# Two-layer gated network with three-branch mixer, split-precision matmuls and on-chip state

A Trainium2 kernel in Tile, and a series of changes to it. Each change is traced through the code, then its result is given.

The kernel runs two layers of feed-forward, three-branch mixer and gated embedding blocks over 544 tokens held in eight SBUF tiles. Products with the streamed weight blocks are formed from rounded `hi` parts and remainders `lo`, as three partial products, and `s_pair` replaces eight block products by seven. Temporaries and weights share 85 one-buffer slots, handed out by `alloc` from a first-in-first-out deque and returned by `release`; a dry run records how many slots each weight unit sees in use, and `fits` tests the look-ahead against that. Small ScalarE and VectorE steps are queued in `self.later` with a wait in ticks or in `self.bg`, and `flush` empties both. The framework derives the semaphores from the order in which the code issues accesses to each tile.

## The inputs

The reference program's inputs, by name, type and shape:

~~~text
x_prompt: float32 [1, 512, 1024]
x_sample: float32 [8, 4, 1024]
state_conv: float32 [2, 8, 2, 512]
state_pool: float32 [2, 8, 15, 512]
p_prompt: float32 [2, 1, 512, 256]
p_sample: float32 [2, 8, 4, 256]
g_ffn1: float32 [2, 1024]
w_ffn1_up: float32 [2, 1024, 5632]
w_ffn1_down: float32 [2, 2816, 1024]
g_mix: float32 [2, 1024]
w_in: float32 [2, 1024, 6144]
a_ln_g: float32 [2, 512]
a_ln_b: float32 [2, 512]
a_ws: float32 [2, 4, 128, 128]
a_bs: float32 [2, 4, 128]
a_out: float32 [2, 512, 1024]
b_conv: float32 [2, 3, 512]
b_out: float32 [2, 512, 1024]
c_w: float32 [2, 4, 128, 128]
c_scale: float32 [2, 512]
c_out: float32 [2, 512, 1024]
w_o: float32 [2, 1024, 1024]
g_ffn2: float32 [2, 1024]
w_ffn2_up: float32 [2, 1024, 5632]
w_ffn2_down: float32 [2, 2816, 1024]
g_ple: float32 [2, 1024]
w_ple_gate: float32 [2, 1024, 1024]
w_ple_proj: float32 [2, 256, 1024]
g_final: float32 [1024]
~~~

## The kernel

This version passes the check below. Parts that the changes do not touch are left out, as marked.

~~~python
from collections import deque
import numpy as np
import concourse.bass as bass
import concourse.tile as tile
from concourse import mybir
F32 = mybir.dt.float32
F32R = mybir.dt.float32r
AF = mybir.ActivationFunctionType
ALU = mybir.AluOpType
PSUM = bass.MemoryType.PSUM
P = 128
L = 2
D = 1024
KD = D // P
SEQ = 512
NS = 8
TS = 4
T = SEQ + NS * TS
HT = T // 2
DFF = 2816
NFF = DFF // P
FF_PARTS = (4, 6, 6, 6)
NPLE = 2
G = 4
EPS = 1e-6
WINS = (2, 4, 8, 16)
LB = 15
CB = 2
PCOLS = LB + SEQ
QCOLS = NS * (LB + TS)
CCOLS = CB + SEQ
UC = 512
UT = UC // P
NSLOT = 85
LOADS = 9
USE_MERGE = 57
AHEAD = 4
MAX_AHEAD = 24
EXTRA = 0, 2, 0, 2, 0, 2, 2, 0
N_PLAIN = 4
RMS_AT = 7, 14
V_TICKS = 9
RMS_AT0 = 8, 1
LAST_AT = 12, 26
TOK0 = T - P
GN_FFN1, GN_MIX, GN_FFN2, GN_PLE = range(4)
PB_GF = L * 4 * KD
PB_CS = PB_GF + KD
PB_CW = PB_CS + L * G
PB_IC = PB_CW + L * 3 * G
PB_N = PB_IC + LB
SI_C = G * NS * CB
SI_N = SI_C + G * NS * LB
SO_CP = 0
SO_CS = SO_CP + G * CB
SO_CN = SO_CS + G * NS * CB
SO_PP = 0
SO_PS = SO_PP + G * LB
SO_PN = SO_PS + G * NS * LB
Z_U, Z_V, Z_B, Z_C, Z_XB, Z_XC, Z_G = 0, 4, 8, 12, 16, 20, 24
PRODUCTS = (("W21", "B11"), ("R2", "T3"), ("R3", "T2"), ("W22", "B21"), ("R1", "T1"), ("W12", "T4"), ("R4", "B22"))
N_WEIGHTS = L * (2 * (D * 2 * DFF + DFF * D) + D * 48 * P + 3 * SEQ * D + G * P * P + 2 * D * D + NPLE * P * D)
def _places(seq):
    places = []
    off = 0
    for i, (kind, spec) in enumerate(seq):
        if kind == "P" or spec[0] == 0:
            u0 = i
            at, off = off, off + P * UC * (1 if kind == "P" else 4)
        places.append((at, u0))
    assert off == N_WEIGHTS
    return places
class Null:
    def __getattr__(self, name):
        return self
    def __call__(self, *a, **k):
        return self
    def __getitem__(self, i):
        return self
NULL = Null()
class Inputs:
    def __init__(self, gain):
        self.gain = gain
        self.sets, self.tiles, self.sl, self.zs, self.fs = [], [], [], [], []
class Kern:
    def __init__(self, nc, ins, outs, sb, pp, plan=None):
        self.nc, self.ins, self.outs = nc, ins, outs
        self.sb = sb
        self.dry = plan is None
        self.seq, self.use = ([], [0]) if self.dry else plan
        self.used = 0
        self.held = ()
        self.keep = False
        self.extra = 0
        self.names = 0
        self.free = deque(range(NSLOT))
        self.owner = {}
        self.x = [self.mk([P, T], f"x{i}") for i in range(KD)]
        self.ps = [pp.tile([P, 2, 512], F32, tag=f"ps{i}", name=f"ps{i}") for i in range(4)]
# ... lines 100 to 124 left out
    def mk(self, shape, name, dt=F32):
        return self.sb.tile(shape, dt, tag=name, name=name)
    def slot(self, dt=F32, shape=(P, T)):
        self.used += 1
        if self.dry:
            self.use[-1] = max(self.use[-1], self.used)
            return NULL, 0
        return self.alloc(dt, shape)
    def alloc(self, dt, shape=(P, T)):
        i = self.free.popleft()
        self.names += 1
        return self.sb.tile(list(shape), dt, tag=f"s{i}", name=f"s{i}_{self.names}"), i
    def drop(self, *slots):
        self.used -= len(slots)
        if not self.dry:
            self.release(slots)
    def release(self, slots):
        self.free.extend(s[1] for s in slots)
    def bank(self, n=2):
        t = [self.ps[(self.psi + i) % 4] for i in range(n)]
        self.psi += n
        return t
    def tick(self):
# ... lines 148 to 153 left out
        while self.bg and self.bg_credit > 0:
            self.bg_credit -= 1
            self.bg.popleft()()
    def background(self, fs, ticks):
        self.bg.extend(fs)
        self.bg_ticks = ticks
        self.bg_credit = 0
    def flush(self):
        while self.bg or self.later:
            while self.bg:
                self.bg.popleft()()
            self.tick()
    def weight(self, u):
        kind, spec = self.seq[u]
        return (PRODUCTS[spec[0]][0] if kind == "S" else ""), *self.places[u]
    def new_raw(self, w, u0, readers):
        t = self.alloc(F32)
        self.raw[w, u0] = [t, readers]
        return t[0][:, :UC]
    def read_raw(self, w, u0):
        return self.raw[w, u0][0][0][:, :UC]
    def done_raw(self, w, u0):
        r = self.raw[w, u0]
        r[1] -= 1
        if r[1] == 0:
            self.release((r[0],))
            del self.raw[w, u0]
    def load(self, u):
        w, at, u0 = self.weight(u)
        dma = self.nc.sync.dma_start
        def src(i=0, n=1):
            return self.ins["wts"][at:at + P * UC * n].rearrange("(p c) -> p c", c=UC * n)[:, i * UC:(i + 1) * UC]
        if w == "":
# ... lines 187 to 195 left out
    def split_add(self, u):
        w, _, u0 = self.weight(u)
        if w in ("R3", "R4"):
            a, b = ("R1", "W21") if w == "R3" else ("R3", "W22")
            self.nc.vector.tensor_add(self.new_raw(w, u0, 2 if w == "R3" else 1), self.read_raw(a, u0), self.read_raw(b, u0))
            self.done_raw(a, u0)
            self.done_raw(b, u0)
    def split_hi(self, u):
        w, _, u0 = self.weight(u)
        self.ops[u] = a, b = self.alloc(F32R), self.alloc(F32R)
        self.nc.scalar.activation(a[0][:, :UC], self.read_raw(w, u0), AF.Copy)
    def split_lo(self, u):
        w, _, u0 = self.weight(u)
        hi, lo = (t[0][:, :UC] for t in self.ops[u])
        self.nc.vector.tensor_sub(lo, self.read_raw(w, u0), hi.bitcast(F32))
        self.done_raw(w, u0)
    def stage(self, i):
        u = self.n_st[i]
        if i and self.n_st[i - 1] <= u:
            self.stage(i - 1)
        (self.load, self.split_add, self.split_hi, self.split_lo)[i](u)
        self.n_st[i] += 1
    def unit(self, entry):
# ... lines 219 to 233 left out
        pair = self.ops.pop(self.u)
        self.held = () if self.keep else pair
        return tuple(t[0][:, :UC] for t in pair)
    def fits(self, v):
        return all(self.use[t + 1] + 2 * (v - t + 1) + LOADS + 4 <= NSLOT for t in range(self.u, min(v + 1, len(self.seq))))
    def take(self, name, l, k, m, n=1):
        if self.left == 0:
            entry = ["P", []] if self.dry else self.seq[self.u + 1]
            self.cur = self.unit(entry)
            self.tick()
            self.left = UT
        assert n <= self.left
        o = UT - self.left
        self.left -= n
        if self.dry:
            self.seq[-1][1].extend((name, l, k, m + i) for i in range(n))
        hi, lo = self.cur
        return hi[:, o * P:(o + n) * P], lo[:, o * P:(o + n) * P]
    def mm3(self, ps, w, xs, first, last):
        wh, wl = w
        xh, xl = xs
        for i, (a, b) in enumerate(((wl, xh), (wh, xh), (wh, xl))):
            for h in range(2):
                bh = b[h] if isinstance(b, tuple) else b[:, h * HT:(h + 1) * HT]
                self.nc.tensor.matmul(ps[:, h, :HT], a, bh,
                                      start=first and i == 0, stop=last and i == 2)
    def gemm(self, outs, kouter=False, hooks=()):
        pst = self.bank(len(outs))
        hooks = dict(hooks)
        n = 0
        if kouter:
            order = [(k, i) for k in range(len(outs[0][3])) for i in range(len(outs))]
        else:
            order = [(k, i) for i, o in enumerate(outs) for k in range(len(o[3]))]
        for k, i in order:
            name, l, m, xs, k0 = outs[i]
            self.mm3(pst[i], self.take(name, l, k0 + k, m), xs[k], k == 0, k == len(xs) - 1)
            n += 1
            if n in hooks:
                hooks[n]()
        return pst
    def mm_s(self, ps, w, xs, q, first, last, go_on=False):
        wh, wl = (a[:, q * P:(q + 1) * P] for a in w)
        xh, xl = xs
        for i, (a, b) in enumerate(((wl, xh), (wh, xh), (wh, xl))):
            self.nc.tensor.matmul(ps, a, b, start=first and i == 0, stop=last and i == 2, skip_group_check=go_on)
    def s_unit(self, i, name, l, m1, m2):
        assert self.left == 0
        return self.unit(("S", (i, name, l, m1, m2)))
    @staticmethod
    def pv(ps):
        return ps[:, :, :HT]
    @staticmethod
    def v2(ap):
        return ap.rearrange("p (h c) -> p h c", h=2)
    def split_to(self, src, hi, lo, scale=None):
        nc = self.nc
        if scale is None:
            nc.scalar.activation(hi, src, AF.Copy)
            nc.vector.tensor_sub(lo, src, hi.bitcast(F32))
        else:
            nc.scalar.activation(hi, src, AF.Copy, scale=scale)
            nc.vector.scalar_tensor_tensor(lo, src, scale, hi.bitcast(F32), op0=ALU.mult, op1=ALU.subtract)
    def rpair(self):
        return self.slot(F32R), self.slot(F32R)
    def split_new(self, src, scale=None):
        a, b = self.rpair()
        hi, lo = a[0][:, :], b[0][:, :]
        self.split_to(src, hi, lo, scale)
        return (hi, lo), (a, b)
    def split_later(self, t_, aps, sls, wait=0):
        nc = self.nc
        a, b = self.rpair()
        hi, lo, src = a[0][:, :], b[0][:, :], t_[0][:, :]
        aps.append((hi, lo))
        sls.extend((a, b))
        def first():
            nc.scalar.activation(hi, src, AF.Copy)
        def fin():
            nc.vector.tensor_sub(lo, src, hi.bitcast(F32))
            self.drop(t_)
        if wait:
            self.later.append((wait, first))
        else:
            first()
        self.later.append((wait + 1, fin))
    def gain(self, l, which, m):
        o = (l * 4 + which) * KD + m
        return self.par[:, o:o + 1]
    def sumsq(self, m):
        nc = self.nc
        if m == 0:
            nc.scalar.activation(self.acc[:, :], self.x[m][:, :], AF.Square)
        else:
            s = self.slot()
            nc.scalar.activation(s[0][:, :], self.x[m][:, :], AF.Square)
            nc.vector.tensor_add(self.acc[:, :], self.acc[:, :], s[0][:, :])
            self.drop(s)
    def next_in(self, nxt, ms):
        if nxt.fs:
            for i in ms:
                if i % 2:
                    fs = nxt.fs[i // 2]
                    fs[0]()
                    fs[1]()
                    self.later += [(1 + n, f) for n, f in enumerate(fs[2:])]
        else:
            for i in ms:
                ap, sl = self.split_new(self.x[i][:, :], nxt.gain(i))
                nxt.tiles.append(ap)
                nxt.sl.extend(sl)
        for i in ms:
            self.sumsq(i)
    def s_inputs(self, gain, full):
# ... lines 348 to 351 left out
        def steps(q):
            st = {}
            sets.append({})
            def load():
                st["e"] = [self.slot() for _ in range(2)]
                for i in range(2):
                    m = 2 * q + i
                    e, x = st["e"][i][0][:, :], self.x[m][:, :]
                    if full:
                        nc.vector.scalar_tensor_tensor(e, x, gain(m), self.rstd[:, :], op0=ALU.mult, op1=ALU.mult)
                    else:
                        nc.scalar.activation(e, x, AF.Copy, scale=gain(m))
            def own(hi, lo=None):
                sl.extend((hi, lo) if lo else (hi,))
                return hi[0], (lo or hi)[0]
            def hi_b():
# ... lines 368 to 370 left out
                if full:
                    st["b"] = [(E1[:, :], a[0][:, :], a[1][:, :], g1)]
                    tiles.append((a[0][:, :], a[1][:, :]))
                else:
                    z = self.slot(F32R)
                    zs.append(z)
                    z = z[0]
                    st["b"] = [(E1[:, h1], a[0][:, h1], a[1][:, h1], g1), (E1[:, h2], z[:, h1], z[:, h2], g1)]
                    tiles.append(((a[0][:, h1], z[:, h1]), (a[1][:, h1], z[:, h2])))
                st["b"].append((E2[:, :], b[0][:, :], b[1][:, :], g2))
                tiles.append((b[0][:, :], b[1][:, :]))
                for src, hi, lo, g in st["b"]:
                    nc.scalar.activation(hi, src, AF.Copy, scale=g)
                st["a"] = a
                for n, t, h in (("B11", a, h1), ("B21", b, h1), ("B22", b, h2)):
                    sets[q][n] = (t[0][:, h], t[1][:, h])
            def lo_b():
                for src, hi, lo, g in st["b"]:
                    if full:
                        nc.vector.tensor_sub(lo, src, hi.bitcast(F32))
                    else:
                        nc.vector.scalar_tensor_tensor(lo, src, g, hi.bitcast(F32), op0=ALU.mult, op1=ALU.subtract)
            def sums():
                A, E = (e[0] for e in st["e"])
                st["t"] = self.slot()
                B = st["t"][0]
# ... lines 397 to 401 left out
            def hi_t():
                A, B = st["e"][0][0], st["t"][0]
# ... lines 404 to 415 left out
            def lo_t():
                for src, hi, lo in st["h"]:
                    nc.vector.tensor_sub(lo, src, hi.bitcast(F32))
                self.drop(st["e"][0], st["t"])
# ... lines 420 to 424 left out
    @staticmethod
    def skew(fs, lo, hi):
        n = len(fs)
        return [fs[d - i + lo][i] for d in range(n + hi - lo) for i in range(lo, hi) if 0 <= d - i + lo < n]
    def tok0(self, i):
        return i * P if i < 4 else TOK0
    def inv_sqrt(self, v, s, r, t):
        nc = self.nc
        nc.scalar.activation(s, v, AF.Sqrt)
        nc.vector.reciprocal(r, s)
        nc.vector.tensor_mul(t, r, r)
        nc.vector.tensor_mul(t, t, v)
        nc.vector.tensor_scalar(t, t, -0.5, 1.5, op0=ALU.mult, op1=ALU.add)
        nc.vector.tensor_mul(r, r, t)
    def tok(self, i):
        return slice(i * P, min((i + 1) * P, T))
# ... lines 441 to 452 left out
    def rms_bc(self, ps, i0=0, i1=5):
# ... lines 454 to 462 left out
        self.drop(self.diag)
    def rms_hooks(self, then=None):
        st = {}
        start, self.start = self.start, False
        def first():
            st["ps"], = self.bank(1)
            self.rms_sum(st["ps"][:, 0, :])
            if start:
                self.later.append((RMS_AT0[1], second))
        def second():
            self.rms_bc(st["ps"])
            if then:
                self.background(*then)
        if start:
            self.later.append((RMS_AT0[0], first))
            return ()
        return tuple(zip(RMS_AT, (first, second)))
    def scaled(self, ps):
        t = self.slot()
        self.nc.vector.tensor_mul(self.v2(t[0][:, :]), self.pv(ps), self.v2(self.rstd[:, :]))
        return t
    def ring_bank(self):
        n = self.psi
        self.psi += 1
        return self.ps[n % 4][:, n // 4 % 2, :]
    def s_pair(self, name, l, m1, m2, sets, s1, s2, last=None):
        nc = self.nc
        h1, h2 = slice(0, HT), slice(HT, T)
        a, b = s1[0], s2[0]
        X, Y, Z, V = (self.ring_bank()[:, :HT] for _ in range(4))
        self.psi += 1
        bank = {"W21": X, "R2": Y, "R3": X, "W22": Z, "R1": X, "W12": V, "R4": X}
        for i, (w, x) in enumerate(PRODUCTS):
            bk = bank[w]
            wt = self.s_unit(i, name, l, m1, m2)
            new = w in ("W21", "R2", "W22", "W12")
            for q, xs in enumerate(sets):
                self.mm_s(bk, wt, xs[x], q, new and q == 0, q == len(sets) - 1, not new)
            if w == "W21":
                nc.scalar.activation(b[:, h1], X, AF.Copy)
            elif w == "R3":
                nc.scalar.activation(a[:, h2], X, AF.Copy)
                nc.vector.tensor_sub(a[:, h1], Y, a[:, h2])
            elif w == "W22":
                nc.vector.tensor_add(b[:, h1], Z, b[:, h1])
            elif w == "R1":
                nc.scalar.activation(b[:, h2], X, AF.Copy)
                nc.vector.tensor_sub(a[:, h2], Y, b[:, h2])
            elif w == "W12":
                nc.vector.tensor_add(a[:, h1], V, a[:, h1])
            elif w == "R4":
                if last:
                    last(b[:, h2], X)
                else:
                    nc.scalar.activation(b[:, h2], X, AF.Copy)
            self.tick()
    def ff_group(self, up, l, j, inp, first, plain, hs, hsl):
        nc = self.nc
        t_, o_ = self.slot(), self.slot()
# ... lines 522 to 526 left out
        def dz():
            nc.scalar.activation(t[:, :], t[:, :], AF.Silu)
        def d1():
            nc.vector.tensor_mul(o[:, :], o[:, :], t[:, :])
        def d2():
            nc.scalar.activation(hi, o[:, :], AF.Copy)
        def d3():
            nc.vector.tensor_sub(lo, o[:, :], hi.bitcast(F32))
            self.drop(t_, o_)
        def d0():
            nc.vector.tensor_mul(t[:, :], t[:, :], self.rstd[:, :])
        def dr():
            nc.vector.tensor_mul(o[:, :], o[:, :], self.rstd[:, :])
# ... lines 540 to 544 left out
            def s0():
                nc.scalar.activation(self.v2(t[:, :]), self.pv(pg), AF.Copy)
                nc.scalar.activation(self.v2(o[:, :]), self.pv(pu), AF.Copy)
            def e0():
                nc.vector.tensor_mul(self.v2(t[:, :]), self.pv(pg), self.v2(self.rstd[:, :]))
            def e1():
                nc.vector.tensor_mul(self.v2(o[:, :]), self.pv(pu), self.v2(t[:, :]))
# ... lines 552 to 561 left out
        self.later += [(1 + i, f) for i, f in enumerate(fin) if f]
    def ffn(self, l, which, inp, nxt, tail=None):
        nc = self.nc
        up, dn = f"w_ffn{which}_up", f"w_ffn{which}_down"
        plain = N_PLAIN if self.start else 1
        def down(m, hs, hsl, j0, last=False):
            pst = self.gemm([(dn, l, m, hs, j0), (dn, l, m + 1, hs, j0)], kouter=last and m == 0)
            for i in range(2):
                xm = self.v2(self.x[m + i][:, :])
                nc.vector.scalar_tensor_tensor(xm, self.pv(pst[i]), 0.5, xm, op0=ALU.mult, op1=ALU.add)
            if last:
                self.next_in(nxt, (m, m + 1))
                if m == 0 and tail:
                    tail()
            if m == KD - 2:
# ... lines 577 to 579 left out
        for n in FF_PARTS:
            hs, hsl = [], []
            items = len(todo)
            for i in range(n):
                j = j0 + i
                self.extra = EXTRA[0] if j < plain else EXTRA[7]
                if j == plain:
                    self.flush()
                    self.drop(*inp.zs)
                self.ff_group(up, l, j, inp, j == 0, j < plain, hs, hsl)
                while len(todo) > items * (n - 1 - i) // n:
                    down(*todo.popleft())
            todo.extend((m, hs, hsl, j0) for m in range(0, KD, 2))
            j0 += n
        self.flush()
        self.drop(*inp.sl)
        self.extra = EXTRA[1]
        while todo:
            down(*todo.popleft(), last=True)
    def layer_consts(self, l):
        nc = self.nc
        q = nc.gpsimd
        nc.sync.dma_start(out=self.wst[:, :, :], in_=self.ins["wst"][l])
        nc.sync.dma_start(out=self.wsd[:, :, :], in_=self.ins["wsd"][l])
        q.affine_select(self.wst[:, :, :], self.wst[:, :, :], pattern=[[0, G], [1, P]],
                        compare_op=ALU.is_ge, fill=0.0, base=0, channel_multiplier=-1)
        q.affine_select(self.wsd[:, :, :], self.wsd[:, :, :], pattern=[[0, G], [1, NS * TS]],
                        compare_op=ALU.is_ge, fill=0.0, base=P - NS * TS, channel_multiplier=-1)
        wsd4 = self.wsd[:, :, :].rearrange("p g (n t) -> p g n t", t=TS)
        q.affine_select(wsd4, wsd4, pattern=[[0, G], [-TS, NS], [0, TS]],
                        compare_op=ALU.is_ge, fill=0.0, base=-(P - NS * TS), channel_multiplier=1)
    @staticmethod
    def nt(ap, t):
        return ap.rearrange("p (n t) -> p n t", t=t)
    def to_seq(self, ps, buf, sbuf, lb):
        nc = self.nc
        r = self.rstd
        n1 = SEQ - HT
        sv = self.nt(sbuf, lb + TS)
        parts = ((buf[:, lb:lb + HT], ps[:, 0, :HT], r[:, :HT]),
                 (buf[:, lb + HT:lb + SEQ], ps[:, 1, :n1], r[:, HT:SEQ]),
                 (sv[:, :, lb:], self.nt(ps[:, 1, n1:HT], TS), self.nt(r[:, SEQ:], TS)))
        for o, i, f in parts:
            nc.vector.tensor_mul(o, i, f)
        return sv
    def mix(self, l, inp, nxt):
        nc = self.nc
# ... lines 627 to 630 left out
        sets, xr, sl = full.sets, full.tiles, full.sl
        steps = self.skew(full.fs, 0, 3) + self.skew(full.fs, 3, 6)
        def W(z):
            return ("w_in", l, z, xg, 0)
        def pair(z1, z2, f=None):
            s1, s2 = self.slot(), self.slot()
            self.s_pair("w_in", l, z1, z2, sets, s1, s2, (lambda out, ps: nc.scalar.activation(out, ps, f)) if f else None)
            if f:
                nc.scalar.activation(s2[0][:, :HT], s2[0][:, :HT], f)
                self.later.append((1, lambda: nc.scalar.activation(s1[0][:, :], s1[0][:, :], f)))
            return s1, s2
        yb, yb_s, conv = [], [], {}
        def conv_in(j, c_, x_, z_=None):
            c, x = c_[0], x_[0]
            sv = self.nt(self.cst[:, :], CB + TS)
            xp, xs_ = (z_[0][:, :SEQ], self.nt(z_[0][:, SEQ:T], TS)) if z_ else (x[:, CB:CCOLS], sv[:, :, CB:])
            ys = self.nt(c[:, SEQ:T], TS)
            conv[j] = c_
            def tap(k):
                return self.par[:, PB_CW + (l * 3 + k) * G + j:PB_CW + (l * 3 + k) * G + j + 1]
            def product():
                nc.vector.memset(x[:, :CB], 0.0)
                nc.vector.tensor_mul(x[:, CB:CCOLS], xp, c[:, :SEQ])
                nc.vector.tensor_mul(sv[:, :, CB:], xs_, self.nt(c[:, SEQ:T], TS))
                if z_:
                    self.drop(z_)
            def first_tap():
                nc.scalar.activation(c[:, :SEQ], x[:, 0:SEQ], AF.Copy, scale=tap(0))
                nc.scalar.activation(ys, sv[:, :, 0:TS], AF.Copy, scale=tap(0))
                nc.scalar.activation(self.cso[:, SO_CP + j * CB:SO_CP + (j + 1) * CB], x[:, CCOLS - CB:CCOLS], AF.Copy)
                o = SO_CS + j * NS * CB
                nc.scalar.activation(self.nt(self.cso[:, o:o + NS * CB], CB), sv[:, :, TS:], AF.Copy)
            def other_taps():
                for k in (1, 2):
                    nc.vector.scalar_tensor_tensor(c[:, :SEQ], x[:, k:k + SEQ], tap(k), c[:, :SEQ], op0=ALU.mult, op1=ALU.add)
                    nc.vector.scalar_tensor_tensor(ys, sv[:, :, k:k + TS], tap(k), ys, op0=ALU.mult, op1=ALU.add)
                self.drop(x_)
            product()
            self.later += [(1, first_tap), (2, other_taps)]
        def conv_state(j):
            sv = self.nt(self.cst[:, :], CB + TS)
            o = j * NS * CB
            nc.scalar.activation(sv[:, :, :CB], self.nt(st_in[0][:, o:o + NS * CB], CB), AF.Copy)
        def conv_x(j, ps):
            x_ = self.slot()
            self.to_seq(ps, x_[0], self.cst[:, :], CB)
            conv_state(j)
            return x_
        def gate_b(j, b_):
            b = b_[0]
            nc.vector.tensor_mul(b[:, :], b[:, :], conv[j][0][:, :])
            self.drop(conv.pop(j))
            self.split_later(b_, yb, yb_s, 1)
        self.extra = EXTRA[2]
        pc, px = self.gemm([W(Z_C), W(Z_XB)], kouter=True, hooks=self.rms_hooks(then=(steps, V_TICKS)))
        conv_in(0, self.scaled(pc), conv_x(0, px))
        def row(name):
            t = self.slot()
            nc.gpsimd.dma_start(out=t[0][:, :SEQ], in_=self.ins[name][l:l + 1, :].partition_broadcast(P))
            return t
        rows = [row("a_ln_g"), row("a_ln_b")]
        vslots = [self.ps[(self.psi + i) % 4] for i in (0, 3, 1)]
        self.psi += 2
        vb = [vslots[i // 2][:, i % 2, :] for i in range(5)]
        self.extra = EXTRA[3]
        vs = [self.slot() for _ in range(5)]
        vt = [s[0] for s in vs]
        mv = self.mv
        def v_in(i):
            nc.scalar.activation(vt[i][:, :SEQ], vb[i], AF.Gelu_apprx_tanh, scale=self.cols[:, 16 + i:17 + i])
        def v_sums(i):
            nc.vector.bn_stats(mv[:, i, 2:8], vt[i][:, :SEQ])
            nc.vector.bn_aggr(mv[:, i, 0:2], mv[:, i, 2:8])
        def v_stat():
            cv = mv[:, :, 2]
            nc.vector.tensor_scalar_add(cv, mv[:, :, 1], EPS)
            self.inv_sqrt(cv, mv[:, :, 3], mv[:, :, 4], mv[:, :, 5])
        def v_norm(i):
            t = vt[i][:, :SEQ]
            nc.vector.tensor_scalar(t, t, mv[:, i, 0:1], mv[:, i, 4:5], op0=ALU.subtract, op1=ALU.mult)
            nc.vector.tensor_mul(t, t, rows[0][0][:, :SEQ])
        def v_bias(i):
            t = vt[i][:, :SEQ]
            nc.vector.tensor_add(t, t, rows[1][0][:, :SEQ])
            if i == 4:
                nc.gpsimd.dma_start(out=self.outs["cv"][l], in_=vt[4][P - NS * TS:, :SEQ])
                self.drop(rows[0], rows[1])
        def v_mm(k, w, i):
            wh, wl = w
            xh, xl = xg[k]
            t0 = self.tok0(i)
            for q, (a, b) in enumerate(((xh, wl), (xh, wh), (xl, wh))):
                nc.tensor.matmul(vb[i], a[:, t0:t0 + P], b, start=(k == 0 and q == 0), stop=(k == KD - 1 and q == 2))
        for k in range(KD - 1):
            w = self.take("w_in", l, k, Z_V, 4)
            for i in range(5):
                v_mm(k, w, i)
        w = self.take("w_in", l, KD - 1, Z_V, 4)
        for i in (0, 2, 4, 1, 3):
            v_mm(KD - 1, w, i)
            v_in(i)
        while self.bg:
            self.bg.popleft()()
        self.drop(*xs)
        for j in range(1, G):
            c_, z_ = pair(Z_C + j, Z_XB + j)
            conv_state(j)
            conv_in(j, c_, self.slot(), z_)
        for j in range(0, G, 2):
            for i, b_ in enumerate(pair(Z_B + j, Z_B + j + 1)):
                gate_b(j + i, b_)
        macc, merged, merged_s = [], [], []
        def merge(m):
            a, b = self.rpair()
            hi, lo, src = a[0][:, :], b[0][:, :], macc[m][0][:, :]
            merged.append((hi, lo))
            merged_s.extend((a, b))
            def fin():
                nc.vector.tensor_sub(lo, src, hi.bitcast(F32))
                self.drop(macc[m])
            self.later += [(1, lambda: nc.scalar.activation(hi, src, AF.Copy)), (2, fin)]
        def gates(br, m):
            return pair(Z_G + br * KD + m, Z_G + br * KD + m + 1, AF.Sigmoid)
        def branch_out(br, m, ts, ys, wn):
            for i, t_ in enumerate(ts):
                t = t_[0]
                py, = self.gemm([(wn, l, m + i, ys, 0)])
                nc.vector.tensor_mul(self.v2(t[:, :]), self.pv(py), self.v2(t[:, :]))
                if len(macc) < KD:
                    macc.append(t_)
                    continue
                mc = macc[m + i][0]
                nc.vector.tensor_add(mc[:, :], mc[:, :], t[:, :])
                self.drop(t_)
                if br == 2 and self.used < USE_MERGE and len(merged) == m + i:
                    merge(m + i)
        def conv_done():
            nc.gpsimd.dma_start(out=self.outs["co"][l], in_=self.cso[:, :])
        pooled, pooled_s = {}, {}
        st_po = self.slot()
        po = st_po[0]
        def pool_in(j, z_, st):
            st["sl"] = [self.slot() for _ in range(4)]
            buf, sm = st["sl"][0][0], st["sl"][3][0]
            nc.vector.memset(buf[:, :LB], 0.0)
            sv = st["sv"] = self.nt(sm[:, :QCOLS], LB + TS)
            nc.scalar.activation(buf[:, LB:PCOLS], z_[0][:, :SEQ], AF.Copy)
            nc.scalar.activation(sv[:, :, LB:], self.nt(z_[0][:, SEQ:T], TS), AF.Copy)
            self.drop(z_)
            o = SI_C + j * NS * LB
            nc.scalar.activation(sv[:, :, :LB], self.nt(st_in[0][:, o:o + NS * LB], LB), AF.Copy)
            nc.scalar.activation(po[:, SO_PP + j * LB:SO_PP + (j + 1) * LB], buf[:, PCOLS - LB:PCOLS], AF.Copy)
            o = SO_PS + j * NS * LB
            nc.scalar.activation(self.nt(po[:, o:o + NS * LB], LB), sv[:, :, TS:], AF.Copy)
        def pool_steps(j, z_):
            win = WINS[j]
            st = {}
            def begin():
                pool_in(j, z_, st)
                buf, ta, tb, sm = (t[0] for t in st["sl"])
                st["cur"] = buf, sm[:, :QCOLS], 1
                st["tmp"] = [(ta, sm[:, QCOLS:2 * QCOLS]), (tb, sm[:, 2 * QCOLS:3 * QCOLS])]
            def double():
                cur, scur, w = st["cur"]
                nx, snx = st["tmp"][0]
                st["tmp"].reverse()
                nc.vector.tensor_add(nx[:, 2 * w - 1:PCOLS], cur[:, 2 * w - 1:PCOLS], cur[:, w - 1:PCOLS - w])
                nc.vector.tensor_add(snx[:, 2 * w - 1:QCOLS], scur[:, 2 * w - 1:QCOLS], scur[:, w - 1:QCOLS - w])
                st["cur"] = nx, snx, 2 * w
            def mean():
                cur, scur, _ = st["cur"]
                buf, out = st["sl"][0][0], st["tmp"][0][0]
                cs = self.nt(scur, LB + TS)
                nc.vector.scalar_tensor_tensor(out[:, :SEQ], cur[:, LB:PCOLS], 1.0 / win, buf[:, LB:PCOLS],
                                               op0=ALU.mult, op1=ALU.subtract)
                nc.vector.scalar_tensor_tensor(self.nt(out[:, SEQ:T], TS), cs[:, :, LB:], 1.0 / win,
                                               st["sv"][:, :, LB:], op0=ALU.mult, op1=ALU.subtract)
                h = win - 1
                nc.vector.tensor_mul(out[:, :h], cur[:, LB:LB + h], self.par[:, PB_IC:PB_IC + h])
                nc.vector.tensor_sub(out[:, :h], out[:, :h], buf[:, LB:LB + h])
                st["o"] = next(t for t in st["sl"] if t[0] is out)
                self.drop(*(t for t in st["sl"] if t is not st["o"]))
            return [begin] + [double] * (win.bit_length() - 1) + [mean, lambda: None, lambda: pool_out(j, st)]
        def pool_out(j, st):
            pooled[j], pooled_s[j] = [], []
            self.split_later(st["o"], pooled[j], pooled_s[j])
            if len(pooled) == G:
                nc.gpsimd.dma_start(out=self.outs["po"][l], in_=po[:, :SO_PN])
                self.drop(st_po, st_in)
        yc, yc_s = [], []
        def c_mix():
            for i, j in enumerate(reversed(range(G))):
                pc, = self.gemm([("c_w", l, 0, pooled[j], j)])
                t_ = self.slot()
                o = PB_CS + l * G + j
                nc.vector.tensor_scalar_mul(self.v2(t_[0][:, :]), self.pv(pc), self.par[:, o:o + 1])
                self.drop(*pooled_s[j])
                self.split_later(t_, yc, yc_s, 1 + i)
            yc.reverse()
        def pool_pair(j):
            z1, z2 = pair(Z_XC + j, Z_XC + j + 1)
            return pool_steps(j + 1, z2) + pool_steps(j, z1)
        self.flush()
        self.background([lambda i=i: v_sums(i) for i in range(5)] + [v_stat] + [lambda i=i, f=f: f(i) for i in range(5) for f in (v_norm, v_bias)], 30)
        self.extra = EXTRA[4]
        for m in range(0, KD, 2):
            branch_out(1, m, gates(1, m), yb, "b_out")
            if m == 0:
                conv_done()
        self.drop(*yb_s)
        us = []
        def u_in(j):
            us.extend(pair(Z_U + j, Z_U + j + 1, AF.Gelu_apprx_tanh))
        ya, ya_s = [], []
        def spatial(g):
            pm, = self.bank(1)
            gc = slice(g * P, (g + 1) * P)
            for n in range(4):
                nc.tensor.matmul(pm[:, 0, n * P:(n + 1) * P], vt[n][:, gc], self.wst[:, g, :], start=True, stop=True)
            s0 = P - NS * TS
            nc.tensor.matmul(pm[:, 1, :NS * TS], vt[4][s0:, gc], self.wsd[s0:, g, :], start=True, stop=True)
            t_ = self.slot()
            t = t_[0]
            bs = rows[0][0][:, gc]
            nc.vector.tensor_add(self.nt(t[:, :SEQ], P), self.nt(pm[:, 0, :], P), bs.unsqueeze(1).to_broadcast([P, 4, P]))
            nc.vector.tensor_add(self.nt(t[:, SEQ:T], TS), self.nt(pm[:, 1, :NS * TS], TS),
                                 bs[:, :TS].unsqueeze(1).to_broadcast([P, NS, TS]))
            nc.vector.tensor_mul(t[:, :], t[:, :], us[g][0][:, :])
            self.drop(us[g])
            self.split_later(t_, ya, ya_s, 2 + g % 2)
            if g == G - 1:
                self.drop(rows[0], *vs)
                if l + 1 < L:
                    self.layer_consts(l + 1)
        self.flush()
        rows[:] = [row("a_bs")]
        for g in range(0, G, 2):
            u_in(g)
            self.flush()
            spatial(g)
            spatial(g + 1)
        ts = gates(0, 0)
        for m in range(0, KD, 2):
            nx = gates(0, m + 2) if m + 2 < KD else None
            branch_out(0, m, ts, ya, "a_out")
            ts = nx
            if m == 0:
                self.background(pool_pair(2), 18)
            if m == 4:
                self.background(pool_pair(0), 8)
        self.drop(*ya_s)
        ts = gates(2, 0)
        self.flush()
        c_mix()
        for m in range(0, KD, 2):
            nx = gates(2, m + 2) if m + 2 < KD else None
            branch_out(2, m, ts, yc, "c_out")
            ts = nx
        self.drop(*yc_s)
        self.drop(*sl)
        for m in range(len(merged), KD):
            merge(m)
        self.flush()
        self.extra = EXTRA[5]
        for m in range(0, KD, 2):
            pst = self.gemm([("w_o", l, m, merged, 0), ("w_o", l, m + 1, merged, 0)], kouter=(m == 0))
            for i in range(2):
                xm = self.x[m + i]
                nc.vector.tensor_add(self.v2(xm[:, :]), self.pv(pst[i]), self.v2(xm[:, :]))
            self.next_in(nxt, (m, m + 1))
        self.drop(*merged_s)
    def ple_inputs(self, l):
        nc = self.nc
        self.pp_in = ([], [])
        for k in range(NPLE):
            t = self.slot()
            nc.gpsimd.dma_start(out=t[0][:, :], in_=self.ins["pT"][l, k])
            ap, sl = self.split_new(t[0][:, :])
            self.pp_in[0].append(ap)
            self.pp_in[1].extend(sl)
            self.drop(t)
    def ple(self, l, inp, nxt):
# ... lines 913 to 915 left out
        def gate(m, ps):
            t_ = self.scaled(ps)
            nc.scalar.activation(t_[0][:, :], t_[0][:, :], AF.Sigmoid)
            return t_
        def proj(m, t_):
            py, = self.gemm([("w_ple_proj", l, m, pp, 0)])
            t = t_[0]
            nc.vector.tensor_mul(self.v2(t[:, :]), self.pv(py), self.v2(t[:, :]))
            nc.vector.tensor_add(self.x[m][:, :], self.x[m][:, :], t[:, :])
            self.drop(t_)
            self.next_in(nxt, (m,))
        def W(m):
            return ("w_ple_gate", l, m, xg, 0)
        self.extra = EXTRA[6]
        p0, p1 = self.gemm([W(0), W(1)], kouter=True, hooks=self.rms_hooks())
        p2, = self.gemm([W(2)])
        self.flush()
        ts = [gate(m, ps) for m, ps in ((0, p0), (1, p1), (2, p2))]
        for m in range(3):
            proj(m, ts[m])
        for m in range(3, KD):
            ps, = self.gemm([W(m)])
            proj(m, gate(m, ps))
        self.drop(*xs)
        self.drop(*pp_s)
    def ple_last(self, l, inp):
        nc = self.nc
        xg = inp.tiles
        pp, _ = self.pp_in
        self.extra = EXTRA[6]
        self.keep = True
        wg, wp, ts = {}, {}, {}
        parts = ((0, 2), (2, 5))
        rms = {}
        def span(h):
            return slice(parts[h][0] * P, min(parts[h][1] * P, T))
        def mm(ps, w, xs, c, first, last):
            for i, (a, b) in enumerate(((w[1], xs[0]), (w[0], xs[0]), (w[0], xs[1]))):
                nc.tensor.matmul(ps, a, b[:, c], start=first and i == 0, stop=last and i == 2)
        def acc_mm(h, store, name, m, xs):
            pst, = self.bank(1)
# ... lines 957 to 962 left out
            return ps
        def gate(h, m, ps=None):
            c = span(h)
            if ps is None:
                ps = acc_mm(h, wg, "w_ple_gate", m, xg)
            t_ = ts[h, m] = self.slot()
            t = t_[0][:, c]
            nc.vector.tensor_mul(t, ps, self.rstd[:, c])
            nc.scalar.activation(t, t, AF.Sigmoid)
# ... lines 972 to 984 left out
        def norm_sum(h):
            rms[h], = self.bank(1)
            self.rms_sum(rms[h][:, 0, :], *parts[h])
        def norm_bc(h):
            self.rms_bc(rms[h], *parts[h])
        def out(h, m):
            c = span(h)
            t = self.slot()
            nc.vector.scalar_tensor_tensor(t[0][:, c], self.x[m][:, c], self.par[:, PB_GF + m:PB_GF + m + 1],
                                           self.rstd[:, c], op0=ALU.mult, op1=ALU.mult)
            (nc.scalar if m % 2 else nc.sync).dma_start(out=self.outs["yT"][m][:, c], in_=t[0][:, c])
            self.drop(t)
# ... lines 997 to 1034 left out
        def gain(l, which):
            return lambda m: self.gain(l, which, m)
# ... lines 1037 to 1060 left out
def _plan():
    k = Kern(NULL, NULL, NULL, NULL, NULL)
    k.run()
    return k.seq, k.use
def _layout(inputs, seq):
    a = {k: np.asarray(v) for k, v in inputs.items()}
    f32 = np.float32
    def block(name, l, k, m):
        if name == "c_w":
            return a[name][l, k + m]
        return a[name][l, k * P:(k + 1) * P, m * P:(m + 1) * P]
# ... lines 1072 to 1087 left out
    par = np.concatenate([
# ... lines 1089 to 1092 left out
        np.tile((1.0 / np.arange(1, LB + 1)).astype(f32), (P, 1)),
# ... lines 1094 to 1098 left out
    wsd = np.tile(ws[:, :, :TS, :TS].transpose(0, 3, 1, 2), (1, P // TS, 1, NS))
# ... lines 1100 to 1105 left out
_IN = {
# ... lines 1107 to 1109 left out
_OUT = {"yT": (KD, P, T), "co": (L, P, SO_CN), "po": (L, P, SO_PN), "cv": (L, NS * TS, SEQ)}
def kernel(**inputs):
# ... lines 1112 to 1115 left out
    ins = {n: nc.dram_tensor(f"in_{n}", s, F32, kind="ExternalInput").ap() for n, s in _IN.items()}
    outs = {n: nc.dram_tensor(f"out_{n}", s, F32, kind="ExternalOutput").ap() for n, s in _OUT.items()}
    with tile.TileContext(nc) as tc:
        with tc.tile_pool(name="sb", bufs=1) as sb, tc.tile_pool(name="pp", bufs=1, space=PSUM) as pp:
# ... lines 1120 to 1125 left out
    def state(st, o, b, t):
        s = st[:, :, o:o + G * b * t].reshape(L, P, G, b, t)
        return np.ascontiguousarray(s.transpose(0, 3, 4, 2, 1)).reshape(L, b, t, G * P)
# ... lines 1129 to 1135 left out
~~~

## The check

Each version is built for the chip and then run in the instruction-level simulator with its race detector on. The run must end, and the outputs must be finite and agree with the reference within bounds. A version can fail by a data race (a PSUM bank conflict among them), a semaphore race, a deadlock, NaN or inf, wrong values, a read of memory that it has not written, or a refusal by the build. The simulator fills memory that was never written with NaN and refuses most reads of bytes that still belong to an earlier tile. Tile gives a tile its slot at its first write; tiles of one tag take their slots in the order in which the code first writes them, while other ready work may be reordered; a deadlock over slots is found when the kernel is built.

## Change 1, to the kernel above

~~~diff
--- before.py
+++ after.py
@@ -312,6 +312,9 @@
         def fin():
             nc.vector.tensor_sub(lo, src, hi.bitcast(F32))
             self.drop(t_)
+        if wait is None:
+            first()
+            return fin
         if wait:
             self.later.append((wait, first))
         else:
@@ -819,19 +822,23 @@
                 self.drop(st_po, st_in)
         yc, yc_s = [], []
         def c_mix():
-            for i, j in enumerate(reversed(range(G))):
+            fin = None
+            for j in reversed(range(G)):
                 pc, = self.gemm([("c_w", l, 0, pooled[j], j)])
                 t_ = self.slot()
                 o = PB_CS + l * G + j
                 nc.vector.tensor_scalar_mul(self.v2(t_[0][:, :]), self.pv(pc), self.par[:, o:o + 1])
                 self.drop(*pooled_s[j])
-                self.split_later(t_, yc, yc_s, 1 + i)
+                if fin:
+                    fin()
+                fin = self.split_later(t_, yc, yc_s, None)
+            fin()
             yc.reverse()
         def pool_pair(j):
             z1, z2 = pair(Z_XC + j, Z_XC + j + 1)
             return pool_steps(j + 1, z2) + pool_steps(j, z1)
         self.flush()
-        self.background([lambda i=i: v_sums(i) for i in range(5)] + [v_stat] + [lambda i=i, f=f: f(i) for i in range(5) for f in (v_norm, v_bias)], 30)
+        self.background([v_stat] + [lambda i=i, f=f: f(i) for i in range(5) for f in (v_norm, v_bias)], 18)
         self.extra = EXTRA[4]
         for m in range(0, KD, 2):
             branch_out(1, m, gates(1, m), yb, "b_out")
~~~

The change lets `split_later` return its `fin` when `wait` is None, has `c_mix` call each `fin` one group later, and removes the `v_sums` calls from the background list. Two things are to be checked: whether every `yc` pair has its `lo` written before `t_` is dropped and `c_out` reads it, and whether `mv[:, i, 0:2]` is written for all five `i` before `v_stat` reads it.

With `wait` None, `split_later` calls `first()`, which writes `hi`, and returns `fin`, which writes `lo` by `tensor_sub` and only then calls `self.drop(t_)`. `c_mix` calls one group's `fin` after the next group's `tensor_scalar_mul`, and the fourth after the loop, so all eight halves are issued before `yc.reverse()`. The loop runs 3, 2, 1, 0, so the reversal puts group 0 first, and the `c_out` products follow `c_mix()`. This place holds.

Columns 0:2 of each row come from `nc.vector.bn_aggr(mv[:, i, 0:2], mv[:, i, 2:8])`, which stands in `v_sums`. `v_sums` is local to `mix`, and its one caller was the list entry that the change deletes. `v_in` ends after its Gelu.

The background list now begins with `v_stat`, whose first instruction, `nc.vector.tensor_scalar_add(cv, mv[:, :, 1], EPS)`, reads column 1 and writes column 2. `inv_sqrt` fills columns 3, 4 and 5. In layer 0 column 1 of `mv` is therefore read for all five rows without its variance ever having been written.

Verdict: it reads memory that it has not written, or goes out of bounds.

Result: the version read memory that it had not written, or went out of bounds.

~~~text
RuntimeError: Attempt to read data for sbuf tensor mv_83 (id: 22) accessed memory that's uninitialized
~~~

## Change 2, to the kernel above

~~~diff
--- before.py
+++ after.py
@@ -33,7 +33,7 @@
 UT = UC // P
 NSLOT = 85
 LOADS = 9
-USE_MERGE = 57
+USE_MERGE = 51
 AHEAD = 4
 MAX_AHEAD = 24
 EXTRA = 0, 2, 0, 2, 0, 2, 2, 0
@@ -312,6 +312,9 @@
         def fin():
             nc.vector.tensor_sub(lo, src, hi.bitcast(F32))
             self.drop(t_)
+        if wait is None:
+            first()
+            return fin
         if wait:
             self.later.append((wait, first))
         else:
@@ -698,7 +701,6 @@
         mv = self.mv
         def v_in(i):
             nc.scalar.activation(vt[i][:, :SEQ], vb[i], AF.Gelu_apprx_tanh, scale=self.cols[:, 16 + i:17 + i])
-        def v_sums(i):
             nc.vector.bn_stats(mv[:, i, 2:8], vt[i][:, :SEQ])
             nc.vector.bn_aggr(mv[:, i, 0:2], mv[:, i, 2:8])
         def v_stat():
@@ -819,19 +821,22 @@
                 self.drop(st_po, st_in)
         yc, yc_s = [], []
         def c_mix():
-            for i, j in enumerate(reversed(range(G))):
+            fin = None
+            for j in range(G):
                 pc, = self.gemm([("c_w", l, 0, pooled[j], j)])
                 t_ = self.slot()
                 o = PB_CS + l * G + j
                 nc.vector.tensor_scalar_mul(self.v2(t_[0][:, :]), self.pv(pc), self.par[:, o:o + 1])
                 self.drop(*pooled_s[j])
-                self.split_later(t_, yc, yc_s, 1 + i)
-            yc.reverse()
+                if fin:
+                    fin()
+                fin = self.split_later(t_, yc, yc_s, None)
+            fin()
         def pool_pair(j):
             z1, z2 = pair(Z_XC + j, Z_XC + j + 1)
             return pool_steps(j + 1, z2) + pool_steps(j, z1)
         self.flush()
-        self.background([lambda i=i: v_sums(i) for i in range(5)] + [v_stat] + [lambda i=i, f=f: f(i) for i in range(5) for f in (v_norm, v_bias)], 30)
+        self.background([v_stat] + [lambda i=i, f=f: f(i) for i in range(5) for f in (v_norm, v_bias)], 18)
         self.extra = EXTRA[4]
         for m in range(0, KD, 2):
             branch_out(1, m, gates(1, m), yb, "b_out")
@@ -857,18 +862,18 @@
                                  bs[:, :TS].unsqueeze(1).to_broadcast([P, NS, TS]))
             nc.vector.tensor_mul(t[:, :], t[:, :], us[g][0][:, :])
             self.drop(us[g])
-            self.split_later(t_, ya, ya_s, 2 + g % 2)
+            self.split_later(t_, ya, ya_s, 1 + g)
             if g == G - 1:
                 self.drop(rows[0], *vs)
                 if l + 1 < L:
                     self.layer_consts(l + 1)
         self.flush()
         rows[:] = [row("a_bs")]
-        for g in range(0, G, 2):
-            u_in(g)
-            self.flush()
+        u_in(0)
+        u_in(2)
+        self.flush()
+        for g in range(G):
             spatial(g)
-            spatial(g + 1)
         ts = gates(0, 0)
         for m in range(0, KD, 2):
             nx = gates(0, m + 2) if m + 2 < KD else None
@@ -877,7 +882,7 @@
             if m == 0:
                 self.background(pool_pair(2), 18)
             if m == 4:
-                self.background(pool_pair(0), 8)
+                self.background(pool_pair(0), 14)
         self.drop(*ya_s)
         ts = gates(2, 0)
         self.flush()
~~~

The change moves the `bn_stats` work into `v_in`, runs `c_mix` in ascending order with directly called `fin`s, runs both `u_in` calls before all `spatial` calls, and retunes several constants. Two things are to be checked: whether `yc[k]` holds the group that row block `k` of `c_out` expects, and whether the four `us` slots held together leave enough of `NSLOT` for the weight loads.

`split_later` appends a pair to `yc` when it is called. The loop is now `for j in range(G)` without a reversal, so the pairs stand as groups 0, 1, 2, 3. In `gemm`, step `k` multiplies `self.take(name, l, k0 + k, m)`, with `k0` 0, by `xs[k]`, so row block `k` of `c_out` meets group `k`. Every `fin` is called inside `c_mix`, the last by the closing `fin()`, ahead of the first `c_out` product.

In the dry run `slot` raises `self.use[-1]` to `self.used`, so the four `us` slots are in the plan that `fits` tests against `NSLOT`. Each `spatial` takes one `t_`, drops one `us` and takes two split slots: 4 `us` become 4 `t_` plus 8 `ya`, 12 in all. The pairwise order reaches 10, so the cost is two slots, one `hi` and `lo` pair of look-ahead. `self.flush()` after `u_in(2)` issues the queued Gelu before `self.drop(us[g])`, so no `us` slot is released with an access still queued.

`v_in` now fills `mv` for 0, 2, 4, 1, 3, all before `v_stat`.

Verdict: it passes the check.

Result: the version passed the check.

## Change 3, to the kernel above

~~~diff
--- before.py
+++ after.py
@@ -312,6 +312,9 @@
         def fin():
             nc.vector.tensor_sub(lo, src, hi.bitcast(F32))
             self.drop(t_)
+        if wait is None:
+            first()
+            return fin
         if wait:
             self.later.append((wait, first))
         else:
@@ -698,7 +701,6 @@
         mv = self.mv
         def v_in(i):
             nc.scalar.activation(vt[i][:, :SEQ], vb[i], AF.Gelu_apprx_tanh, scale=self.cols[:, 16 + i:17 + i])
-        def v_sums(i):
             nc.vector.bn_stats(mv[:, i, 2:8], vt[i][:, :SEQ])
             nc.vector.bn_aggr(mv[:, i, 0:2], mv[:, i, 2:8])
         def v_stat():
@@ -819,19 +821,23 @@
                 self.drop(st_po, st_in)
         yc, yc_s = [], []
         def c_mix():
-            for i, j in enumerate(reversed(range(G))):
+            fin = None
+            for j in reversed(range(G)):
                 pc, = self.gemm([("c_w", l, 0, pooled[j], j)])
                 t_ = self.slot()
                 o = PB_CS + l * G + j
                 nc.vector.tensor_scalar_mul(self.v2(t_[0][:, :]), self.pv(pc), self.par[:, o:o + 1])
                 self.drop(*pooled_s[j])
-                self.split_later(t_, yc, yc_s, 1 + i)
+                if fin:
+                    fin()
+                fin = self.split_later(t_, yc, yc_s, None)
+            fin()
             yc.reverse()
         def pool_pair(j):
             z1, z2 = pair(Z_XC + j, Z_XC + j + 1)
             return pool_steps(j + 1, z2) + pool_steps(j, z1)
         self.flush()
-        self.background([lambda i=i: v_sums(i) for i in range(5)] + [v_stat] + [lambda i=i, f=f: f(i) for i in range(5) for f in (v_norm, v_bias)], 30)
+        self.background([v_stat] + [lambda i=i, f=f: f(i) for i in range(5) for f in (v_norm, v_bias)], 18)
         self.extra = EXTRA[4]
         for m in range(0, KD, 2):
             branch_out(1, m, gates(1, m), yb, "b_out")
~~~

The change moves the `bn_stats` and `bn_aggr` calls from the background list into `v_in`, and has `c_mix` call each `fin` returned by `split_later` one group later. Two things are to be checked: whether `mv` holds the statistics of all five tiles before `v_stat` reads them, and whether each `yc` pair has both `hi` and `lo` written before `t_` is dropped and `c_out` reads them.

`v_in(i)` now issues the Gelu into `vt[i]`, then `nc.vector.bn_stats(mv[:, i, 2:8], vt[i][:, :SEQ])`, then the `bn_aggr` into `mv[:, i, 0:2]`. Its caller is `for i in (0, 2, 4, 1, 3):`, which names each of the five tiles once. `v_stat` enters the background list only after that loop, and `self.bg.popleft()` takes it ahead of every `v_norm`. It reads column 1 and overwrites columns 2 to 5, whose raw statistics `bn_aggr` has already consumed. All five rows are written before the read, in code order on tracked tiles.

For `c_mix`, `wait` None makes `split_later` call `first()` at once and hand back `fin`. The loop calls the previous `fin` after the next group's `tensor_scalar_mul`, and `fin()` after the loop covers the fourth: four `first` calls and four `fin` calls. Each `fin` issues `tensor_sub` into `lo` before `self.drop(t_)`, so `t_` is free only after its last read. The loop runs 3 to 0 and `yc.reverse()` restores 0 to 3. The first `c_out` product comes after `c_mix()` returns, so both halves of every pair stand.

Verdict: it passes the check.

Result: the version passed the check.

## Change 4, on top of change 3

~~~diff
--- before.py
+++ after.py
@@ -828,10 +828,7 @@
                 o = PB_CS + l * G + j
                 nc.vector.tensor_scalar_mul(self.v2(t_[0][:, :]), self.pv(pc), self.par[:, o:o + 1])
                 self.drop(*pooled_s[j])
-                if fin:
-                    fin()
-                fin = self.split_later(t_, yc, yc_s, None)
-            fin()
+                self.split_later(t_, yc, yc_s, 1 + i)
             yc.reverse()
         def pool_pair(j):
             z1, z2 = pair(Z_XC + j, Z_XC + j + 1)
~~~

The change has `c_mix` queue its splits through `split_later` with wait `1 + i` again, while the loop header stays `for j in reversed(range(G))`. Two things are to be checked: whether `i` is bound to a usable wait whenever `c_mix` runs, and whether the queued `first` and `fin` of every `yc` pair are issued before the first `c_out` product reads that pair.

Nothing inside `c_mix` assigns `i` any more, so the name refers to the variable of the enclosing `mix`. The last statement of `mix` that binds it before `c_mix()` is `for i, b_ in enumerate(pair(Z_B + j, Z_B + j + 1)):`, which leaves 1. The list comprehension in the `background` call and the loop in `branch_out` have an `i` of their own, and `for i in range(2):` of the `w_o` part comes later. All four splits therefore get wait 2, and the leftover `fin = None` is unused.

The four `c_w` blocks fill one unit of `UT` 4, and its tick falls in the first `take`, before any split is queued. Four `first` entries then wait 2 ticks and four `fin` entries wait 3, so `hi` precedes `lo`, and `self.drop(t_)` follows in `fin`.

`nx = gates(2, m + 2)` comes next, and its `s_pair` calls `self.tick()` after each of seven products. Seven covers three, so all eight halves are issued before `branch_out(2, m, ts, yc, "c_out")` reads them. The reversed loop and `yc.reverse()` leave group 0 first.

Verdict: it passes the check.

Result: the version passed the check.

## Change 5, on top of change 2

~~~diff
--- before.py
+++ after.py
@@ -647,29 +647,27 @@
             c, x = c_[0], x_[0]
             sv = self.nt(self.cst[:, :], CB + TS)
             xp, xs_ = (z_[0][:, :SEQ], self.nt(z_[0][:, SEQ:T], TS)) if z_ else (x[:, CB:CCOLS], sv[:, :, CB:])
+            nc.vector.memset(x[:, :CB], 0.0)
+            nc.vector.tensor_mul(x[:, CB:CCOLS], xp, c[:, :SEQ])
+            nc.vector.tensor_mul(sv[:, :, CB:], xs_, self.nt(c[:, SEQ:T], TS))
+            if z_:
+                self.drop(z_)
+            o = j * NS * CB
+            nc.scalar.activation(self.cso[:, SO_CP + j * CB:SO_CP + (j + 1) * CB], x[:, CCOLS - CB:CCOLS], AF.Copy)
+            o = SO_CS + j * NS * CB
+            nc.scalar.activation(self.nt(self.cso[:, o:o + NS * CB], CB), sv[:, :, TS:], AF.Copy)
             ys = self.nt(c[:, SEQ:T], TS)
+            for k in range(3):
+                o = PB_CW + (l * 3 + k) * G + j
+                wk = self.par[:, o:o + 1]
+                if k == 0:
+                    nc.scalar.activation(c[:, :SEQ], x[:, 0:SEQ], AF.Copy, scale=wk)
+                    nc.scalar.activation(ys, sv[:, :, 0:TS], AF.Copy, scale=wk)
+                else:
+                    nc.vector.scalar_tensor_tensor(c[:, :SEQ], x[:, k:k + SEQ], wk, c[:, :SEQ], op0=ALU.mult, op1=ALU.add)
+                    nc.vector.scalar_tensor_tensor(ys, sv[:, :, k:k + TS], wk, ys, op0=ALU.mult, op1=ALU.add)
+            self.drop(x_)
             conv[j] = c_
-            def tap(k):
-                return self.par[:, PB_CW + (l * 3 + k) * G + j:PB_CW + (l * 3 + k) * G + j + 1]
-            def product():
-                nc.vector.memset(x[:, :CB], 0.0)
-                nc.vector.tensor_mul(x[:, CB:CCOLS], xp, c[:, :SEQ])
-                nc.vector.tensor_mul(sv[:, :, CB:], xs_, self.nt(c[:, SEQ:T], TS))
-                if z_:
-                    self.drop(z_)
-            def first_tap():
-                nc.scalar.activation(c[:, :SEQ], x[:, 0:SEQ], AF.Copy, scale=tap(0))
-                nc.scalar.activation(ys, sv[:, :, 0:TS], AF.Copy, scale=tap(0))
-                nc.scalar.activation(self.cso[:, SO_CP + j * CB:SO_CP + (j + 1) * CB], x[:, CCOLS - CB:CCOLS], AF.Copy)
-                o = SO_CS + j * NS * CB
-                nc.scalar.activation(self.nt(self.cso[:, o:o + NS * CB], CB), sv[:, :, TS:], AF.Copy)
-            def other_taps():
-                for k in (1, 2):
-                    nc.vector.scalar_tensor_tensor(c[:, :SEQ], x[:, k:k + SEQ], tap(k), c[:, :SEQ], op0=ALU.mult, op1=ALU.add)
-                    nc.vector.scalar_tensor_tensor(ys, sv[:, :, k:k + TS], tap(k), ys, op0=ALU.mult, op1=ALU.add)
-                self.drop(x_)
-            product()
-            self.later += [(1, first_tap), (2, other_taps)]
         def conv_state(j):
             sv = self.nt(self.cst[:, :], CB + TS)
             o = j * NS * CB
@@ -683,7 +681,7 @@
             b = b_[0]
             nc.vector.tensor_mul(b[:, :], b[:, :], conv[j][0][:, :])
             self.drop(conv.pop(j))
-            self.split_later(b_, yb, yb_s, 1)
+            self.split_later(b_, yb, yb_s)
         self.extra = EXTRA[2]
         pc, px = self.gemm([W(Z_C), W(Z_XB)], kouter=True, hooks=self.rms_hooks(then=(steps, V_TICKS)))
         conv_in(0, self.scaled(pc), conv_x(0, px))
@@ -728,7 +726,7 @@
             for i in range(5):
                 v_mm(k, w, i)
         w = self.take("w_in", l, KD - 1, Z_V, 4)
-        for i in (0, 2, 4, 1, 3):
+        for i in range(5):
             v_mm(KD - 1, w, i)
             v_in(i)
         while self.bg:
~~~

The change issues all of `conv_in` at once instead of through `self.later`, splits `gate_b`'s result without a wait, and finishes the `vb` tiles in ascending order. Two things are to be checked: whether the products in `x` and `self.cst` are formed before tap 0 overwrites `c`, and whether each `vb[i]` has its last accumulating matmul before `v_in(i)` reads it.

`conv_in` now issues the `memset` of `x[:, :CB]`, then both products: `xp` times `c[:, :SEQ]` into `x[:, CB:CCOLS]`, and `xs_` times the tail of `c` into `sv[:, :, CB:]`. The tap with `k == 0` comes after them and is the first writer of `c` here, reading `x` and `sv`. Taps 1 and 2 add into `c`, and `self.drop(x_)` follows the last read. `conv_state(j)` is called before `conv_in`, so the two history columns of `sv` are present too. The two `cso` copies read `x` and `sv`, which no tap changes.

For `vb`, `v_mm(KD - 1, w, i)` issues the products with `k == KD - 1`, the last carrying `stop`, and `v_in(i)` stands on the next line. Each `vb[i]` is 512 fp32 columns, one whole bank. The Trainium skill's PSUM page says the clear of a starting matmul covers the bank of its output only, so the five sums, in five banks, leave each other intact in any order.

`gate_b` writes `hi` at once and queues `fin`; the `self.flush()` ahead of branch 1 issues every `fin` still queued before `yb` is read.

Verdict: it passes the check.

Result: the version passed the check.

## Change 6, on top of change 4

~~~diff
--- before.py
+++ after.py
@@ -701,6 +701,7 @@
         mv = self.mv
         def v_in(i):
             nc.scalar.activation(vt[i][:, :SEQ], vb[i], AF.Gelu_apprx_tanh, scale=self.cols[:, 16 + i:17 + i])
+        def v_sums(i):
             nc.vector.bn_stats(mv[:, i, 2:8], vt[i][:, :SEQ])
             nc.vector.bn_aggr(mv[:, i, 0:2], mv[:, i, 2:8])
         def v_stat():
@@ -834,7 +835,7 @@
             z1, z2 = pair(Z_XC + j, Z_XC + j + 1)
             return pool_steps(j + 1, z2) + pool_steps(j, z1)
         self.flush()
-        self.background([v_stat] + [lambda i=i, f=f: f(i) for i in range(5) for f in (v_norm, v_bias)], 18)
+        self.background([lambda i=i: v_sums(i) for i in range(5)] + [v_stat] + [lambda i=i, f=f: f(i) for i in range(5) for f in (v_norm, v_bias)], 30)
         self.extra = EXTRA[4]
         for m in range(0, KD, 2):
             branch_out(1, m, gates(1, m), yb, "b_out")
~~~

The change takes `bn_stats` and `bn_aggr` out of `v_in` into a separate `v_sums` and puts five `v_sums` calls back at the head of the background list, with 30 ticks. Two things are to be checked: whether all five `v_sums` are issued before `v_stat` reads `mv`, and whether the `i` in `c_mix`'s `1 + i` is bound to a usable wait when it runs.

The background list again starts with five entries `lambda i=i: v_sums(i)`, each with its own `i` from 0 to 4, then `v_stat`, then ten entries of `v_norm` and `v_bias`: 16 in all. `tick` and `flush` take them with `self.bg.popleft()`, so the five pairs of `bn_stats` and `bn_aggr` are issued first and `mv[:, :, 1]` is complete when `v_stat` reads it. Each `v_sums(i)` reads `vt[i]`, which `v_in(i)` filled earlier. The 30 ticks set the pace only: the `self.flush()` before `rows[:] = [row("a_bs")]` issues whatever is left ahead of `spatial`.

`c_mix` binds no `i`, so `1 + i` uses the variable of `mix`. The restored comprehension keeps its own `i`; the last loop that binds the outer one is `for i, b_ in enumerate(pair(Z_B + j, Z_B + j + 1)):`, ending at 1. Each split thus waits 2 ticks for `first` and 3 for `fin`. `gates(2, m + 2)` makes seven ticks before the first `c_out` product, so every `yc` pair is written by then.

Verdict: it passes the check.

Result: the version passed the check.

## Change 7, on top of change 2

~~~diff
--- before.py
+++ after.py
@@ -828,10 +828,8 @@
                 o = PB_CS + l * G + j
                 nc.vector.tensor_scalar_mul(self.v2(t_[0][:, :]), self.pv(pc), self.par[:, o:o + 1])
                 self.drop(*pooled_s[j])
-                if fin:
-                    fin()
-                fin = self.split_later(t_, yc, yc_s, None)
-            fin()
+                self.split_later(t_, yc, yc_s, 1 + i)
+            yc.reverse()
         def pool_pair(j):
             z1, z2 = pair(Z_XC + j, Z_XC + j + 1)
             return pool_steps(j + 1, z2) + pool_steps(j, z1)
~~~

The change has `c_mix` queue its splits through `split_later` with wait `1 + i` and reverse `yc` at the end, while the loop header stays `for j in range(G)`. Two things are to be checked: whether `yc[k]` holds the group that row block `k` of `c_out` multiplies, and whether `i` is bound to a usable wait when `c_mix` runs.

`split_later` appends each pair to `yc` at the call. With `for j in range(G)` the list is filled with groups 0, 1, 2, 3, and the added `yc.reverse()` turns it into 3, 2, 1, 0. `branch_out` passes the list as `ys` to `gemm([(wn, l, m + i, ys, 0)])`, where step `k` multiplies row block `k0 + k`, with `k0` 0, by `xs[k]`. Row block 0 of `c_out` therefore multiplies group 3, block 1 group 2, block 2 group 1 and block 3 group 0.

In `c_mix` the name `i` is that of `mix`, left at 1 by `for i, b_ in enumerate(pair(Z_B + j, Z_B + j + 1)):`. Each `first` waits 2 ticks and each `fin` 3, and the seven ticks of `gates(2, m + 2)` issue them before the first `c_out` product. Every tile is written and released in order, so nothing stops the run.

The crossed sums go into `macc` and through `w_o` into `self.x`. Layer 1 starts from a wrong `x`, so its `co`, `po` and `cv` states and the final `yT` come out with wrong values.

Verdict: it gives wrong values.

Result: the version gave wrong values.

~~~text
output 0 (1, 512, 1024): relative error 7.908e-01 (under 2e-2 is asked for); farthest at (0, 347, 305): 2.7459847927093506 for -1.36680269241333
output 1 (8, 4, 1024): relative error 7.861e-01 (under 2e-2 is asked for); farthest at (5, 2, 124): 1.1737918853759766 for -2.39388370513916
output 2 (2, 1, 2, 512): relative error 6.113e-01 (under 2e-2 is asked for); farthest at (1, 0, 0, 93): 4.651848793029785 for 0.3332764208316803
output 3 (2, 8, 2, 512): relative error 6.130e-01 (under 2e-2 is asked for); farthest at (1, 6, 0, 2): 1.3820377588272095 for -4.554545879364014
output 4 (2, 1, 15, 512): relative error 4.584e-01 (under 2e-2 is asked for); farthest at (1, 0, 4, 374): 2.7256665229797363 for -0.1258545070886612
[cut]
~~~
